# A change to a kernel

A Trainium2 kernel in raw Bass. Each change is traced through the code before it is run; then its result is given, and at the end why.

## The inputs

From the reference program:

~~~python
D_MODEL = 1024
BATCH = 1
SEQ = 256
DEPTH = 2
N_HEADS = 8
N_KV_HEADS = 2
HEAD_DIM = 64
ATTN_WIDTH = N_HEADS * HEAD_DIM
KV_WIDTH = N_KV_HEADS * HEAD_DIM
WINDOW = 128
ROT_DIM = HEAD_DIM // 4
ROPE_THETA = 500000.0
HGRN_HEADS = 4
HGRN_HEAD_DIM = 128
HGRN_WIDTH = HGRN_HEADS * HGRN_HEAD_DIM
CHUNK = 64
NORM_EPS = 1e-6
MASK_VALUE = -1e30
SPLITS = (ATTN_WIDTH, KV_WIDTH, KV_WIDTH, ATTN_WIDTH,
          HGRN_WIDTH, HGRN_WIDTH, HGRN_WIDTH, HGRN_WIDTH,
          D_MODEL, D_MODEL)
IN_WIDTH = 2 * ATTN_WIDTH + 2 * KV_WIDTH + 4 * HGRN_WIDTH + 2 * D_MODEL
DEPTH_2 = 1
N_ATT_HEADS = 8
ATT_WIDTH = N_ATT_HEADS * HEAD_DIM
Q_BLOCK = 128
CONV_WIDTH = 512
CONV_K = 3
N_GROUPS = 4
EXPERTS_PER_GROUP = 4
N_EXPERTS = N_GROUPS * EXPERTS_PER_GROUP
TOP_K_IN_GROUP = 2
D_EXPERT = 256
PLE_DIM = 256
EPS = 1e-6
NEG_INF = -1e30
PROJ_SIZES = (ATT_WIDTH, ATT_WIDTH, ATT_WIDTH, N_ATT_HEADS,
              CONV_WIDTH, CONV_WIDTH, CONV_WIDTH, D_MODEL, D_MODEL)
def setup_inputs(seed=0):
    out = dict(first_inputs(seed))
    for name, value in second_inputs(seed + 1).items():
        if name != "x":
            out[name + "_2"] = value
    return out
def setup_inputs(seed=0):
    import zlib
    import numpy as np
    out = dict(_drawn_inputs(seed))
    spreads = {}
    factors = {'attn_sinks': 8.0,
     'lb_logits': 6.515,
     'q_norm_g_2': 3.968,
     'k_norm_g_2': 4.785,
     'b_rg_2': 3.176,
     'b_re_2': 21.435,
     'ple_norm_g_2': 6.364}
    for name, (base, spread) in spreads.items():
        noise = np.random.default_rng([zlib.crc32(name.encode()), seed]).standard_normal(out[name].shape)
        drawn = base * np.exp(spread * noise) if base else spread * noise
        out[name] = __import__('jax').numpy.asarray(drawn.astype(out[name].dtype))
    for name, factor in factors.items():
        out[name] = (out[name] * factor).astype(out[name].dtype)
    return out
~~~

## The kernel

This version passes the check below. Parts that the changes do not touch are left out, as marked.

~~~python
from contextlib import ExitStack
import numpy as np
import concourse.bass as bass
from concourse import mybir
F32 = mybir.dt.float32
F32R = mybir.dt.float32r
I32 = mybir.dt.int32
U8 = mybir.dt.uint8
ALU = mybir.AluOpType
ACT = mybir.ActivationFunctionType
AX = mybir.AxisListType.X
P = 128
TT = 2
D = 1024
HEAD = 64
KT = D // P
W = 512
RING = 3
# ... lines 19 to 23 left out
B1_COLS = dict(fh=1792, qh=1280, vh=2304, kv=512, q=0, z=768, g=2816, ga0=3328, ga1=3840, gb0=4352, gb1=4864)
def group_tiles(matrix, col, width, row_tiles):
    return [(matrix, k, 4, col, width) for k in range(0, row_tiles, 4)]
# ... lines 27 to 34 stand in the diff
B2_COLS = dict(q=0, k=512, v=1024, cc=2056, cu=2568, cb=1544, ga0=3080, ga1=3592, gb0=4104, gb1=4616)
# ... lines 36 to 43 stand in the diff
TM = T2 + NT2
EXPERTS = 16
# ... lines 46 to 63 left out
def slot_before(t):
    return t - RING if t < TM + RING else None if t == TM + RING else t - RING - 1
# ... lines 66 to 77 stand in the diff
        self.base = base
        self.first = first
        n = len(names)
        self.per = [(n + (p == first)) // 2 for p in range(2)]
    def turn(self, name, layer=0):
        i = self.names.index(name)
        pair = (self.first + i) % 2
        return pair, layer * self.per[pair] + self.base[pair] + i // 2 + 1
# ... lines 86 to 94 left out
AUX1 = Turns(JOBS1, [0, 1], 1)
AUX2 = Turns(JOBS2, [AUX1.base[p] + 2 * AUX1.per[p] for p in range(2)], 1)
MM1 = Turns(MM_GROUPS1, [0, 0], 0)
MM2 = Turns(GROUPS2, [2 * n for n in MM1.per], 0)
LAST1 = last_tiles(GROUPS1, B1_TILES, 0)
LAST2 = last_tiles(GROUPS2, B2_TILES, T2)
# ... lines 101 to 104 left out
for _c in COLS:
# ... lines 106 to 109 left out
def build(nc, A, out):
    ctx = ExitStack()
    with ctx:
        def sb(name, shape, dt=F32):
            return ctx.enter_context(nc.sbuf_tensor("sb_" + name, shape, dt))
        def sem(name):
            return ctx.enter_context(nc.semaphore(name))
# ... lines 117 to 121 left out
        hT_hi = sb("hT_hi", [P, KT, TT * P], F32R)
        hT_lo = sb("hT_lo", [P, KT, TT * P], F32R)
        aT_hi = sb("aT_hi", [P, 4, TT * P], F32R)
        aT_lo = sb("aT_lo", [P, 4, TT * P], F32R)
# ... lines 126 to 128 left out
        ga = sb("ga", [P, KT, TT * P])
        gb = sb("gb", [P, KT, TT * P])
# ... lines 131 to 208 left out
        E = [xm[:, 0:1024], xm[:, 1024:2048]]
# ... lines 210 to 245 left out
        def part(first, *shape):
# ... lines 247 to 261 left out
        by_size, minus_at, order, before = part(582, 4), part(586, 4), part(590, 4), part(594, 4)
# ... lines 263 to 268 left out
        mm = [ctx.enter_context(nc.psum_tensor(f"mm{i}", [P, 1024], F32)) for i in range(2)]
        aux = [ctx.enter_context(nc.psum_tensor(f"aux{i}", [P, 1024], F32)) for i in range(2)]
        last_out = [mm[0][:, 0:W], mm[0][:, W:W + W // 2], mm[1][:, 0:W // 2]]
        raw_loaded = [sem(f"raw_loaded{i}") for i in range(RING + 1)]
        hi_split, lo_split, tile_done = sem("hi_split"), sem("lo_split"), sem("tile_done")
        mm_free = [sem(f"mm_free{i}") for i in range(2)]
        aux_ready = [sem(f"aux_ready{i}") for i in range(2)]
        aux_free = [sem(f"aux_free{i}") for i in range(2)]
# ... lines 277 to 280 left out
        hT_hi_ready, hT_lo_ready = sem("hT_hi_ready"), sem("hT_lo_ready")
        names = ("ident_ready", "iota_ready", "amask_ready", "cols_ready", "setup_pe", "lb_in", "lb_exp",
                 "rope_in", "rope_sin", "layer_cols", "gain_now", "r_ready", "diag_ready", "qh_scaled",
# ... lines 284 to 290 stand in the diff
                 "pT_lo_ready", "xT_ready", "x_hi_ready", "x_lo_ready", "router_ready", "shift_ready", "exp_ready",
                 "ffn_gain_in", "iota_done", "consts_ready", "ghot_ready", "rank_ready", "total_ready", "order_ready", "at_ready", "order_chain", "pick_ready", "slot_diag_ready",
# ... lines 293 to 297 left out
        S = {n: sem(n) for n in names}
# ... lines 299 to 317 left out
                engine.dma_start(dst, src).then_inc(loaded, 16)
# ... lines 319 to 325 stand in the diff
            def load(t, halves, sofar):
                sp.wait_ge(lo_split, sofar + 1)
                sp.sem_inc(S["load_begun"], 1)
                (dst, src), second = halves
                if t % NT1 in (0, 1):
                    sp.dma_start(dst, src).then_inc(S["half_loaded%d" % (t % NT1)], 16)
                    sp.sem_inc(raw_loaded[slot(t)], 16)
# ... lines 333 to 335 left out
            def halves(t, tile, layer=None):
# ... lines 337 to 485 left out
        def _(pe):
# ... lines 487 to 521 left out
            def group_T(tiles, first, sofar, acts, turn, acts_wait=None, between=None, mid=None, first_half=None):
                pair, value = turn
                pe.wait_ge(mm_free[pair], value)
                for j in range(len(tiles)):
                    def body(parts):
                        for k in range(4):
                            if first_half is not None and j == 0 and k == 2:
                                pe.wait_ge(lo_split, sofar + (RING + 1))
                            if mid is not None and j == 0 and k == 2:
                                mid()
                            if first_half is not None and j == 1 and k == 0:
                                pe.wait_ge(S["half_lo"], first_half + 1)
                            if first_half is not None and j == 1 and k == 2:
                                pe.wait_ge(lo_split, sofar + (RING + 2))
                            if first_half is not None and j == 0 and k < 2:
                                if k == 0:
                                    first_products(mm[pair], parts, acts, acts_wait, first_half)
                                continue
                            if acts_wait is not None:
                                acts_wait(j * 4 + k)
                            for c in range(4):
                                last = products_T(mm[pair][:, c * 256:(c + 1) * 256], parts, k, c,
                                                  [a[:, j * 4:j * 4 + 4] for a in acts],
                                                  j == 0 and k == 0 and c % 2 == 0, j == len(tiles) - 1 and k == 3)
                        return last
# ... lines 547 to 553 stand in the diff
                for j, tile in enumerate(tiles):
                    nk, n = tile[2], tile[4]
                    if j == 0:
                        pe.wait_ge(free[pair], value)
                    def body(parts):
                        for k in range(nk):
                            if first_half is not None and k == 0:
# ... lines 561 to 567 stand in the diff
                            for tt in range(TT):
                                last = products(banks[pair][:, tt * W:tt * W + n], lhs, j * 4 + k, tt,
                                                [q[:, k, :] for q in parts], j == 0 and k == 0,
                                                j == n_tiles - 1 and k == nk - 1)
                        return last
                    use_tile(first + j, sofar + j, body, n, nk * n, first_half)
                    if between is not None:
                        between(j)
            def begin(turn):
                pair, value = turn
                pe.wait_ge(aux_free[pair], value)
                return aux[pair]
            def end(turn, last):
                last.then_inc(aux_ready[turn[0]], 1)
            def transposes(turn, blocks):
                ps = begin(turn)
                for i, b in enumerate(blocks):
                    last = pe.transpose(ps[:, i * P:(i + 1) * P], b, ident[:])
                end(turn, last)
            def x_transposes(turn, h, halves):
# ... lines 588 to 593 stand in the diff
                for tt in range(TT):
                    last = pe.matmul(ps[:, tt * P:(tt + 1) * P], ones[:], diag[:, tt, :], start=True, stop=True)
                end(turn, last)
            hT, aT, bT = (hT_hi, hT_lo), (aT_hi, aT_lo), (bT_hi, bT_lo)
            def hT_part(use):
                def wait(k):
                    pe.wait_ge(hT_lo_ready, use * KT + (k + 1))
                return wait
# ... lines 602 to 642 left out
            def keep_busy(times):
                for i in range(times):
                    pe.matmul(aux[0][:, 0:P], ident[:], ident[:], start=True, stop=True)
# ... lines 646 to 653 left out
            for L in range(2):
                def job(name):
                    return AUX1.turn(name, L)
# ... lines 657 to 703 left out
                def col_transposes():
                    if L == 0:
                        pe.wait_ge(in_rows, 16 * 9)
                        pe.transpose(mm[1][:, W:W + N_COLS], colrows, ident[0:N_COLS, 0:N_COLS]).then_inc(S["setup_pe"], 1)
                after = {0: [col_transposes], 1: [lambda: spread_r(job("RB"), L + 1)], 6: [lambda: level("pair")], 7: [lambda: level(2)], 8: [lambda: level(3)],
                         9: [lambda: level(4)], 10: [q_transposes, k_transposes],
                         11: [lambda: scores(0), lambda: level(5)], 12: [lambda: scores(1)],
                         13: [lambda: p_transposes(job("P0"), 0, L), lambda: level(6)],
                         14: [lambda: pvs(0), lambda: scores(2)],
                         15: [lambda: p_transposes(job("P1"), 1, L), lambda: level(7)],
# ... lines 714 to 719 stand in the diff
                        for f in after.get(first + j, ()):
                            f()
# ... lines 722 to 728 stand in the diff
                         first_half=L * 2 + 1 if i == 0 else None)
# ... lines 730 to 745 stand in the diff
            def job(name):
                return AUX2.turn(name)
# ... lines 748 to 774 left out
            def p2_transposes():
                pe.wait_ge(in_p, 16)
                transposes(job("PT"), [p_tok[:, tt, c * P:(c + 1) * P] for c in range(2) for tt in range(TT)])
            after = {1: [forget_logits], 3: [lambda: spread_r(job("RB"), 3)], 4: [q2_transposes],
                     5: [k2_transposes],
                     6: [lambda: scores2(0)], 7: [lambda: scores2(1)], 8: [lambda: p_transposes(job("P0"), 0, 2)],
# ... lines 781 to 787 stand in the diff
                        f()
# ... lines 789 to 809 stand in the diff
                pe.wait_ge(S["xT_ready"], 4 * half + 4)
                if half == 0:
# ... lines 812 to 871 left out
            def up(s, part):
# ... lines 873 to 876 left out
                if part == 0:
                    if s == 1:
# ... lines 879 to 884 stand in the diff
                        if k < 3:
                            pe.wait_ge(S["quarter_lo"], 3 * part + k + 1)
# ... lines 887 to 897 left out
                last.then_inc(tile_done, 1)
# ... lines 899 to 907 left out
            def down(s):
# ... lines 909 to 912 left out
                lhs = bT if s % 2 else aT
# ... lines 914 to 974 left out
        def _(act):
# ... lines 976 to 980 left out
            def link(ins):
                chain[0] += 1
                ins.then_inc(S["act_chain"], 1)
                act.wait_ge(S["act_chain"], chain[0])
            def release(ins, free, value, event):
                ins.then_inc(free, 1)
                act.wait_ge(free, value + 1)
                act.sem_inc(event, 1)
# ... lines 989 to 1007 left out
            def root():
                for tt in range(TT):
                    ins = act.activation(st[:, 6 + tt:7 + tt], st[:, 2 + tt:3 + tt], ACT.Sqrt, bias=st[:, 4 + tt:5 + tt],
                                         scale=1.0 / D)
                ins.then_inc(std_ready, 1)
            def split_T(turn, h, gains, use):
                pair, value = turn
                act.wait_ge(aux_ready[pair], value)
# ... lines 1016 to 1021 stand in the diff
                for i in range(n_heads):
# ... lines 1023 to 1026 left out
            def copy_out(dst, turn, width, event, func=ACT.Copy, **kw):
                pair, value = turn
                act.wait_ge(aux_ready[pair], value)
# ... lines 1030 to 1039 left out
            for L in range(2):
# ... lines 1041 to 1053 left out
                def sigmoids():
# ... lines 1055 to 1057 left out
                    act.activation(kTh[:], fT, ACT.Sigmoid, scale=-1.0).then_inc(S["sig_ready"], 1)
# ... lines 1059 to 1064 left out
                def mm_out(name, dst, event, func=ACT.Copy):
                    pair, value = MM1.turn(name, L)
                    act.wait_ge(S["r_ready"], L + 1)
                    act.wait_ge(tile_done, L * NT1 + (LAST1[name] + RING + 1))
                    for tt in range(TT):
                        ins = act.activation(dst[:, tt, :], mm[pair][:, tt * W:(tt + 1) * W], func, scale=r[:, tt:tt + 1])
                    release(ins, mm_free[pair], value, event)
# ... lines 1072 to 1080 stand in the diff
                    act.activation(logf, logf, ACT.Exp).then_inc(S["E_ready"], 1)
                def level_exp(j):
# ... lines 1083 to 1085 left out
                def kv_out():
                    pair, value = MM1.turn("kv", L)
                    act.wait_ge(S["k_taken"], L + 1)
                    for tt in range(TT):
                        ins = act.activation(v_sb[:, tt, :], mm[pair][:, tt * W + P:tt * W + 2 * P], ACT.Copy,
                                             scale=r[:, tt:tt + 1])
# ... lines 1092 to 1106 left out
                def hgrn_norm():
# ... lines 1108 to 1113 left out
                def b_split():
                    pair, value = AUX1.turn("BT", L)
                    act.wait_ge(aux_ready[pair], value)
                    act.activation(bT_hi[:, :, :].rearrange("p a b -> p (a b)"), aux[pair][:, :], ACT.Copy,
                                   scale=lcols[:, 8:9]).then_inc(S["bT_hi_ready"], 1)
# ... lines 1119 to 1121 left out
                def z_silu():
                    act.wait_ge(S["z_scaled"], L + 1)
                    act.activation(z[:, :, :], z[:, :, :], ACT.Silu).then_inc(S["z_ready"], 1)
                def T_out(dst, name, width, event, **kw):
                    copy_out(dst, AUX1.turn(name, L), width, event, **kw)
                steps = {
# ... lines 1128 to 1135 left out
                    13: [lambda: exps(1, L, 4), lambda: sink_exp(1, 4)],
                    14: [lambda: T_out(pT[:], "P0", 1024, S["pT_ready"]), lambda: level_exp(7), z_silu,
# ... lines 1138 to 1150 stand in the diff
                for i in range(1, NT1):
                    layer_hi(i + 2)
# ... lines 1153 to 1165 left out
            act.activation(by_half(wf_hi), wf_twice, ACT.Copy).then_inc(S["wf_hi_ready"], 1)
# ... lines 1167 to 1169 left out
            def second_root():
# ... lines 1171 to 1174 left out
                act.activation(st[:, 6:8], st[:, 0:2], ACT.Sqrt, bias=one[:, 0:1], scale=1.0 / D).then_inc(std_ready, 1)
            def v_out():
                pair, value = MM2.turn("v")
                act.wait_ge(tile_done, LAST2["v"] + RING + 1)
# ... lines 1179 to 1187 stand in the diff
                act.activation(f_exp, f_exp, ACT.Ln, bias=one[:, 1:2]).then_inc(S["f_exp"], 1)
            def head_norm(i, name):
                pair, value = MM2.turn(name)
                act.wait_ge(tile_done, LAST2[name] + RING + 1)
                act.wait_ge(S["r_ready"], 4)
                for tt in range(TT):
                    ins = act.activation(E[0][:, tt * W:(tt + 1) * W], mm[pair][:, tt * W:(tt + 1) * W], ACT.Square,
                                         scale=r[:, tt:tt + 1])
# ... lines 1196 to 1201 left out
            def split_out(dst, name, width, event):
                pair, value = AUX2.turn(name)
                act.wait_ge(aux_ready[pair], value)
                act.activation(dst, aux[pair][:, 0:width], ACT.Copy).then_inc(event, 1)
            def unit_high(u):
                pair, value = AUX2.turn(f"V{u}")
                act.wait_ge(aux_ready[pair], value)
                act.activation(unit_of(aT_hi, u), unit_psum(aux[pair], u), ACT.Copy).then_inc(S["aT_hi_ready"], 1)
            def y_split():
                act.wait_ge(S["y_ready"], 1)
                act.activation(bT_hi[:, :, :].rearrange("p a b -> p (a b)"), kTh[:], ACT.Copy).then_inc(S["bT_hi_ready"], 1)
            steps = {
# ... lines 1214 to 1216 left out
                6: [v_out,
                    lambda: T_out(kT2[:], "KT", S["kT_ready"], scale=cols[:, COL_AT["k_gain"]:COL_AT["k_gain"] + 1])],
                7: [lambda: exps(0, 2, 8)],
                8: [lambda: exps(1, 2, 4)],
# ... lines 1221 to 1231 stand in the diff
                act.wait_ge(raw_loaded[slot(t)], 32 * loads_of(t))
                if slot_before(t) is not None:
                    act.wait_ge(tile_done, RING + slot_before(t) + 1)
                else:
                    act.wait_ge(S["gather_ready"], 2)
                act.activation(his[slot(t)], raws[slot(t)], ACT.Copy).then_inc(hi_split, 1)
            def router_in(h):
                pair, value = AUX2.turn("R%d" % h)
                act.wait_ge(aux_ready[pair], value)
                for k in (0, 1):
                    act.activation(xT[:, 4 * h + k, :], aux[pair][:, k * 256:(k + 1) * 256], ACT.Copy,
                                   scale=gains_of("ffn_norm")[:, 4 * h + k:4 * h + k + 1]).then_inc(S["xT_ready"], 1)
# ... lines 1244 to 1277 left out
            for h in range(2):
# ... lines 1279 to 1284 left out
                for k in range(4):
                    act.activation(hT_hi[:, 4 * h + k, :], mm[h][:, k * 256:(k + 1) * 256], ACT.Copy,
                                   scale=ffn_gain[:, 4 * h + k:4 * h + k + 1]).then_inc(hT_hi_ready, 1)
# ... lines 1288 to 1351 left out
        def _(dve):
            chain = [0]
            def link(ins):
                chain[0] += 1
                ins.then_inc(S["dve_chain"], 1)
                dve.wait_ge(S["dve_chain"], chain[0])
            def release(ins, free, value, event=None):
                ins.then_inc(free, 1)
                dve.wait_ge(free, value + 1)
                if event is not None:
                    dve.sem_inc(event, 1)
            def tt_(out_, a, b, op):
                return dve.tensor_tensor(out_, a, b, op)
# ... lines 1365 to 1458 left out
            def softmax_in(u, n, turn, sinks):
# ... lines 1460 to 1475 left out
                if sinks is not None:
                    link(tt_(paired(ast[:, 3, a:a + nh]), hs, paired(ast[:, 1, a:a + nh]), ALU.add))
                    dve.sem_inc(S["sinkexp_in"], 1)
                dve.sem_inc(S["S_ready"], 1)
            def softmax_norm(u, n, sinks):
# ... lines 1481 to 1483 left out
                if sinks is not None:
                    dve.wait_ge(S["sinkexp_ready"], n * 3 + (u + 1))
                    link(tt_(ast[:, 2, a:a + nh], ast[:, 2, a:a + nh], ast[:, 4, a:a + nh], ALU.add))
                link(dve.reciprocal(ast[:, 0, a:a + nh], ast[:, 2, a:a + nh]))
# ... lines 1488 to 1504 stand in the diff
                cs = slice(c * W, (c + 1) * W)
                ins = tt_(x[:, :, cs], x[:, :, cs], banks[pair][:, :].rearrange("p (t n) -> p t n", t=TT), ALU.add)
                release(ins, free[pair], value)
# ... lines 1508 to 1510 left out
            for h in range(2):
                dve.wait_ge(in_x[h], 16)
                dve.sem_inc(x_ready, 1)
# ... lines 1514 to 1548 left out
            for L in range(2):
# ... lines 1550 to 1565 left out
                def by_feature_out(name, dst, event=None):
                    scaled(dst, MM1.turn(name, L), L * NT1 + (LAST1[name] + RING + 1), event)
# ... lines 1568 to 1619 left out
                def level_factors(j):
                    m = 1 << (j - 1)
                    e = E[j % 2 == 0]
                    dve.wait_ge(S["E_ready"], level_count(j, L))
                    def half(t, i):
                        return t.rearrange("p (n two m) -> p n two m", two=2, m=m)[:, :, i, :]
                    tt_(half(e, 0), half(e, 0), half(kTh[:, :], 0), ALU.mult)
                    tt_(half(e, 1), half(e, 1), half(qTh[:, :], 1), ALU.mult).then_inc(S["W_ready"], 1)
                def take_level(j):
                    pair, value = AUX1.turn(f"L{j}", L)
                    dve.wait_ge(aux_ready[pair], value)
                    dve.sem_inc(S["level_seen"], 1)
                    ins = dve.copy_predicated(acc[:, :].rearrange("p (i t) -> p i t", i=8),
                                              lmask[:, LEVELS.index(j):LEVELS.index(j) + 1, :].broadcast_to([P, 8, P]),
                                              aux[pair][:, :].rearrange("p (i t) -> p i t", i=8))
                    release(ins, aux_free[pair], value, S["acc_ready"] if j == 7 else None)
# ... lines 1636 to 1661 left out
                def hgrn_norm():
# ... lines 1663 to 1665 left out
                    dve.sem_inc(S["oss_ready"], 1)
# ... lines 1667 to 1674 left out
                def b_rest():
# ... lines 1676 to 1683 left out
                def a_rest():
                    dve.wait_ge(S["aT_hi_ready"], L + 1)
                    tt_(aT_lo[:, :, :], a_T, aT_hi[:, :, :].bitcast(F32), ALU.subtract).then_inc(S["aT_lo_ready"], 1)
                def wait_z():
                    dve.wait_ge(S["z_ready"], L + 1)
                def unit_in(u):
                    softmax_in(u, L, AUX1.turn(f"S{u}", L), sinks)
                def unit_norm(u):
                    softmax_norm(u, L, sinks)
                def unit_out(u):
                    pair, value = AUX1.turn(f"V{u}", L)
                    dve.wait_ge(aux_ready[pair], value)
                    ins = tt_(unit_of(a_T, u), unit_psum(aux[pair], u), unit_of(z, u), ALU.mult)
                    release(ins, aux_free[pair], value)
                    if u == 2:
                        dve.sem_inc(S["a_ready"], 1)
# ... lines 1700 to 1707 stand in the diff
                    6: [lambda: take_level("pair"), lambda: level_factors(2), lambda: level_diffs(3)],
                    8: [lambda: take_level(2), lambda: level_factors(3), k_rope, lambda: level_diffs(4)],
                    9: [lambda: take_level(3), lambda: level_factors(4)],
                    10: [lambda: level_diffs(5), lambda: take_level(4), q_rope], 11: [lambda: level_factors(5)],
                    12: [lambda: level_diffs(6), lambda: unit_in(0), lambda: take_level(5), lambda: level_factors(6),
                         lambda: unit_norm(0), lambda: by_feature_out("z", z_flat, S["z_scaled"])],
# ... lines 1714 to 1729 stand in the diff
                    30: [lambda: add_x(MM1.turn("o1", L), L * NT1 + (LAST1["o1"] + RING + 1), 1),
                         lambda: dve.sem_inc(x_ready, 1)],
# ... lines 1732 to 1742 left out
            tt_(by_half(wf_lo), wf_twice, by_half(wf_hi).bitcast(F32), ALU.subtract).then_inc(S["wf_lo_ready"], 1)
# ... lines 1744 to 1757 left out
            def by_feature_out(name, dst, event=None):
                scaled(dst, MM2.turn(name), LAST2[name] + RING + 1, event)
# ... lines 1760 to 1794 left out
                dve.wait_ge(tile_done, LAST2["cu"] + RING + 1)
# ... lines 1796 to 1812 left out
                dve.wait_ge(tile_done, LAST2["cb"] + RING + 1)
# ... lines 1814 to 1820 left out
            def a_rest(lo_, hi_, name, width, n, event):
                pair, value = AUX2.turn(name)
                dve.wait_ge(aux_ready[pair], value)
                dve.wait_ge(S["aT_hi_ready"], n)
                ins = tt_(lo_.rearrange("p a b -> p (a b)"), aux[pair][:, 0:width],
                          hi_.rearrange("p a b -> p (a b)").bitcast(F32), ALU.subtract)
                release(ins, aux_free[pair], value, event)
            def unit_in(u):
                softmax_in(u, 2, AUX2.turn(f"S{u}"), None)
            def unit_norm(u):
                softmax_norm(u, 2, None)
            def unit_rest(u):
                pair, value = AUX2.turn(f"V{u}")
# ... lines 1834 to 1841 stand in the diff
                7: [lambda: unit_in(0)], 8: [lambda: unit_in(1), lambda: unit_norm(0), lambda: by_feature_out("cc", E[1])],
# ... lines 1843 to 1856 stand in the diff
            }
            def router_in(h):
                pair, value = AUX2.turn("R%d" % h)
                dve.wait_ge(aux_ready[pair], value)
# ... lines 1861 to 1871 left out
            def constants():
# ... lines 1873 to 1876 left out
                ts_(group_id, iota1[:, 0:4], -1.0, ALU.add)
                link(dve.memset(below, 0.0))
                for i in range(1, 4):
                    ins = dve.memset(below[:, i, 0:i], 1.0)
                link(ins)
            steps[25] = [constants]
            for i in range(1, NT2 + 1):
                for f in steps.get(i, ()):
                    f()
                if T2 + i + 2 <= TM and i not in (1, 2, 4):
                    low(T2 + i + 2, 2048, T2 + i + 2)
            def split_low(t):
                dve.wait_ge(hi_split, t + RING + 1)
                tt_(los[slot(t)], raws[slot(t)], his[slot(t)].bitcast(F32), ALU.subtract).then_inc(lo_split, 1)
# ... lines 1891 to 1896 left out
            tt_(of_x(x_lo, 0), x_half(0), of_x(x_hi, 0).bitcast(F32), ALU.subtract).then_inc(S["x_lo_ready"], 1)
# ... lines 1898 to 1901 left out
                ins = dve.scalar_tensor_tensor(out=logits[:, tt, :], in0=aux[AUX2.turn("R0")[0]][:, tt * W:tt * W + 20],
                                               scalar=r[:, tt:tt + 1], in1=bias[:, 8:28], op0=ALU.mult, op1=ALU.add)
            link(ins)
            fives = logits.rearrange("p t (s f) -> p (t s) f", f=4)
            def places(rows, picked, over_, level_, counted_, hot_):
                n = rows.shape[1]
                own = rows.unsqueeze(3).broadcast_to([P, n, 4, 4])
                other = rows.unsqueeze(2).broadcast_to([P, n, 4, 4])
# ... lines 1910 to 2073 left out
    for name, value in inputs.items():
# ... lines 2075 to 2084 left out
~~~

## The check

Each version is built for the chip and then run in the instruction-level simulator with its race detector on. The run must end, and the outputs must be finite and agree with the reference within bounds. A version can fail by a data race, a semaphore race, a deadlock, NaN or inf, wrong values, a read of memory that it has not written, or a refusal by the build. The simulator fills memory that was never written with NaN and refuses most reads of bytes that still belong to an earlier tile.

## Change 1, to the kernel above

~~~diff
--- before.py
+++ after.py
@@ -27,8 +27,8 @@
 B1_TILES = []
 for _name, _col in B1_COLS.items():
     B1_TILES += group_tiles("w_in", _col, 256 if _name == "kv" else W, KT)
-for _m in ("w_up_attn", "w_up_hgrn"):
-    B1_TILES += group_tiles(_m, 0, W, 4) + group_tiles(_m, W, W, 4)
+for _c in (0, W):
+    B1_TILES += group_tiles("w_up_attn", _c, W, 4) + group_tiles("w_up_hgrn", _c, W, 4)
 B1_TILES += group_tiles("w_out", 0, W, KT) + group_tiles("w_out", W, W, KT)
 NT1 = len(B1_TILES)
 assert NT1 % RING == 0
@@ -36,8 +36,8 @@
 B2_TILES = []
 for _name, _col in B2_COLS.items():
     B2_TILES += group_tiles("w_in_2", _col, W, KT)
-for _m in ("w_out_conv_2", "w_out_att_2"):
-    B2_TILES += group_tiles(_m, 0, W, 4) + group_tiles(_m, W, W, 4)
+for _c in (0, W):
+    B2_TILES += group_tiles("w_out_conv_2", _c, W, 4) + group_tiles("w_out_att_2", _c, W, 4)
 B2_TILES += group_tiles("w_o_2", 0, W, KT) + group_tiles("w_o_2", W, W, KT)
 NT2 = len(B2_TILES)
 T2 = 2 * NT1
@@ -66,12 +66,12 @@
 def loads_of(t):
     return sum(slot(u) == slot(t) for u in range(t + 1))
 JOBS1 = ["N1", "RB", "Lpair", "L2", "L3", "L4", "QT", "KT", "S0", "L5", "S1", "P0", "L6", "V0", "S2", "P1", "L7",
-         "V1", "L8", "P2", "OH", "V2", "BT", "O0", "N0"]
-JOBS2 = ["N1", "FL", "RB", "QT", "KT", "S0", "S1", "P0", "V0", "S2", "P1", "V1", "P2", "V2", "PT",
+         "V1", "L8", "P2", "OH", "V2", "BT", "H0", "O0", "H1", "N0"]
+JOBS2 = ["N1", "FL", "RB", "QT", "KT", "S0", "S1", "P0", "V0", "S2", "P1", "V1", "P2", "V2", "H0", "PT", "H1",
          "R0", "R1"]
-GROUPS1 = list(B1_COLS) + ["a0", "a1", "b0", "b1", "o0", "o1"]
+GROUPS1 = list(B1_COLS) + ["a0", "b0", "a1", "b1", "o0", "o1"]
 MM_GROUPS1 = [n for n in GROUPS1 if n != "o0"]
-GROUPS2 = list(B2_COLS) + ["b0", "b1", "a0", "a1", "o0", "o1"]
+GROUPS2 = list(B2_COLS) + ["b0", "a0", "b1", "a1", "o0", "o1"]
 class Turns:
     def __init__(self, names, base, first):
         self.names = names
@@ -284,7 +284,7 @@
                  "fT_ready", "sig_ready", "log_ready", "kTh_ready", "qTh_ready",
                  "vh_ready", "D_ready", "k_taken", "q_taken", "E_ready", "W_ready", "acc_ready", "sc128_ready",
                  "qk_ready", "v_ready", "qT_ready", "kT_ready", "S_ready", "p_ready", "p_normed", "z_scaled", "sinkexp_in",
-                 "sinkexp_ready", "pT_ready", "z_ready", "g_ready", "gate_in", "gate_ready", "osq_ready", "oss_ready",
+                 "sinkexp_ready", "pT_ready", "z_ready", "g_ready", "gate_ready", "merged", "osq_ready", "oss_ready",
                  "ostd_ready", "b_ready", "bT_hi_ready", "bT_lo_ready", "a_ready", "aT_hi_ready", "aT_lo_ready",
                  "wf_zero", "wf_hi_ready", "wf_lo_ready", "f_bias_in", "f_abs", "f_exp", "cT_ready", "qsq_ready", "qss_ready",
                  "qstd_ready", "q2_ready", "y_ready", "x1_ready",
@@ -319,7 +319,7 @@
         def load_x(engine, h):
             c = slice(h * W, (h + 1) * W)
             engine.dma_start(x[:, :, c], A["x"].rearrange("(t p) d -> p t d", p=P)[:, :, c]).then_inc(in_x[h], 16)
-        def by_feature(t, c):
+        def by_half_of(t, c):
             return t[:, 4 * c:4 * c + 4, :].rearrange("p k t -> p (k t)")
         @block.sync
         def _(sp):
@@ -547,7 +547,7 @@
                     use_tile(first + j, sofar + j, body, W, first_half=first_half)
                     if between is not None:
                         between(j)
-            def group(tiles, first, sofar, lhs, turn, lhs_wait=None, between=None, mid=None, in_aux=False, first_half=None):
+            def group(tiles, first, sofar, lhs, turn, lhs_wait=None, between=None, mid=None, in_aux=False, first_half=None, mid_at=2):
                 pair, value = turn
                 banks, free = (aux, aux_free) if in_aux else (mm, mm_free)
                 n_tiles = len(tiles)
@@ -561,7 +561,7 @@
                                 pe.wait_ge(S["half_lo"], first_half + j)
                             if first_half is not None and k == 2:
                                 pe.wait_ge(lo_split, sofar + (RING + 1 + j))
-                            if mid is not None and j == 0 and k == 2:
+                            if mid is not None and j == 0 and k == mid_at:
                                 mid()
                             if lhs_wait is not None:
                                 lhs_wait(j * 4 + k)
@@ -588,6 +588,10 @@
                 if halves is not None:
                     pe.wait_ge(x_ready, halves)
                 transposes(turn, [x[:, tt, k * P:(k + 1) * P] for k in range(4 * h, 4 * h + 4) for tt in range(TT)])
+            def h_transposes(turn, n, halves, c):
+                pe.wait_ge(S["merged"], n)
+                mine = by_half_of(halves, c)
+                transposes(turn, [mine[:, tt * W + k * P:tt * W + (k + 1) * P] for k in range(4) for tt in range(TT)])
             def spread_r(turn, n):
                 pe.wait_ge(S["diag_ready"], n)
                 ps = begin(turn)
@@ -714,6 +718,7 @@
                          16: [lambda: pvs(1), lambda: level(8)],
                          17: [lambda: p_transposes(job("P2"), 2, L), hgrn_out],
                          18: [lambda: pvs(2)], 19: [b_transposes],
+                         24: [lambda: h_transposes(job("H0"), L * 2 + 1, gb, 0)],
                          28: [lambda: x_transposes(job("N0"), 0, L * 2 + 3)]}
                 def between_from(first):
                     def between(j):
@@ -722,7 +727,7 @@
                     return between
                 t = 0
                 for i, name in enumerate(GROUPS1[:11]):
-                    form = group_T if name in ("fh", "qh", "z", "ga0", "ga1", "gb0", "gb1") else group
+                    form = group_T if name in ("fh", "qh", "z") else group
                     form(B1_TILES[t:t + 2], t, L * NT1 + t, hT, MM1.turn(name, L),
                          hT_part(L * 2) if i == 0 else None, between_from(t),
                          (lambda: x_transposes(job("N1"), 1, L * 2 + 2)) if i == 0 else None,
@@ -730,16 +735,18 @@
                     if i == 0:
                         pe.wait_ge(S["cols_ready"], 1)
                     t += 2
-                for i, name in enumerate(("a0", "a1", "b0", "b1")):
+                for i, name in enumerate(("a0", "b0", "a1", "b1")):
                     if i == 0:
                         pe.wait_ge(S["aT_lo_ready"], L + 1)
-                    if i == 2:
+                    if i == 1:
                         pe.wait_ge(S["bT_lo_ready"], L + 1)
-                    group_T(B1_TILES[t:t + 1], t, L * NT1 + t, aT if i < 2 else bT, MM1.turn(name, L))
+                    group(B1_TILES[t:t + 1], t, L * NT1 + t, bT if i % 2 else aT, MM1.turn(name, L),
+                          between=between_from(t))
                     t += 1
                 for i, name in enumerate(("o0", "o1")):
                     group(B1_TILES[t:t + 2], t, L * NT1 + t, hT, AUX1.turn("O0", L) if i == 0 else MM1.turn(name, L),
-                          hT_part(L * 2 + 1) if i == 0 else None, between_from(t), in_aux=i == 0)
+                          hT_part(L * 2 + 1) if i == 0 else None, between_from(t),
+                          (lambda: h_transposes(job("H1"), L * 2 + 2, gb, 1)) if i == 0 else None, in_aux=i == 0, mid_at=3)
                     if i == 0:
                         pe.sem_inc(aux_ready[AUX1.turn("O0")[0]], 1)
                     t += 2
@@ -781,7 +788,7 @@
                      9: [lambda: pvs2(0), lambda: scores2(2)], 10: [lambda: p_transposes(job("P1"), 1, 2)],
                      11: [lambda: pvs2(1)], 12: [lambda: p_transposes(job("P2"), 2, 2)],
                      13: [lambda: pvs2(2)],
-                     23: [p2_transposes], 26: [lambda: x_transposes(job("R0"), 0, 7)]}
+                     22: [lambda: h_transposes(job("H0"), 5, ga, 0)], 23: [p2_transposes], 26: [lambda: x_transposes(job("R0"), 0, 7)]}
             def between_from(first):
                 def between(j):
                     for f in after.get(first + j, ()):
@@ -789,21 +796,21 @@
                 return between
             t = 0
             for i, name in enumerate(GROUPS2[:10]):
-                form = group if name in ("q", "k", "v") else group_T
+                form = group_T if name in ("cc", "cu", "cb") else group
                 form(B2_TILES[t:t + 2], T2 + t, T2 + t, hT, MM2.turn(name), hT_part(4) if i == 0 else None,
                      between_from(t), (lambda: x_transposes(job("N1"), 1, 6)) if i == 0 else None,
                      first_half=5 if i == 0 else None)
                 t += 2
-            for i, name in enumerate(("b0", "b1", "a0", "a1")):
+            for i, name in enumerate(("b0", "a0", "b1", "a1")):
                 if i == 0:
                     pe.wait_ge(S["bT_lo_ready"], 3)
-                if i == 2:
+                if i == 1:
                     pe.wait_ge(S["aT_lo_ready"], 5)
-                group_T(B2_TILES[t:t + 1], T2 + t, T2 + t, bT if i < 2 else aT, MM2.turn(name), between=between_from(t))
+                group(B2_TILES[t:t + 1], T2 + t, T2 + t, aT if i % 2 else bT, MM2.turn(name), between=between_from(t))
                 t += 1
             for i, name in enumerate(("o0", "o1")):
                 group(B2_TILES[t:t + 2], T2 + t, T2 + t, hT, MM2.turn(name), hT_part(5) if i == 0 else None,
-                      between_from(t))
+                      between_from(t), (lambda: h_transposes(job("H1"), 6, ga, 1)) if i == 0 else None, mid_at=3)
                 t += 2
             logits_at = aux[AUX2.turn("R0")[0]]
             def router(half):
@@ -879,6 +886,8 @@
                         pe.wait_ge(S["slots_taken"], 1)
                     if s >= 2:
                         pe.wait_ge(S["hid_ready"], s - 1)
+                if s == 0 and part == 0:
+                    keep_busy(8)
                 for k in range(4):
                     if s == 0:
                         pe.wait_ge(hT_lo_ready, 6 * KT + 4 * part + k + 1)
@@ -1016,6 +1025,13 @@
                 for k in range(4):
                     act.activation(hT_hi[:, 4 * h + k, :], aux[pair][:, k * 256:(k + 1) * 256], ACT.Copy,
                                    scale=gains[:, 4 * h + k:4 * h + k + 1]).then_inc(hT_hi_ready, 1)
+            def split_H(turn, c):
+                pair, value = turn
+                act.wait_ge(aux_ready[pair], value)
+                for j in range(2):
+                    k = 4 * c + 2 * j
+                    act.activation(hT_hi[:, k:k + 2, :].rearrange("p k t -> p (k t)"), aux[pair][:, j * W:(j + 1) * W], ACT.Copy
+                                   ).then_inc(hT_hi_ready, 2)
             def exps(u, n, n_heads):
                 act.wait_ge(S["S_ready"], n * 3 + (u + 1))
                 w = 1024 // n_heads
@@ -1072,9 +1088,9 @@
                 def qh_silu():
                     act.wait_ge(S["qh_scaled"], L + 1)
                     act.activation(qTh[:], qTh[:], ACT.Silu).then_inc(S["qTh_ready"], 1)
-                def gate(n, half):
-                    act.wait_ge(S["gate_in"], L * 4 + n)
-                    act.activation(half, half, ACT.Sigmoid).then_inc(S["gate_ready"], 1)
+                def gate(name, gates):
+                    dst = by_half_of(gates, int(name[2])).rearrange("p (t n) -> p t n", t=TT)
+                    mm_out(name, dst, S["gate_ready"], ACT.Sigmoid)
                 def pair_exp():
                     act.wait_ge(S["D_ready"], level_count("pair", L))
                     act.activation(fT, logf, ACT.Exp, scale=-1.0)
@@ -1138,13 +1154,14 @@
                          lambda: mm_out("g", g, S["g_ready"], ACT.Silu)],
                     15: [lambda: level_exp(8), lambda: exps(2, L, 4), lambda: sink_exp(2, 4)],
                     16: [lambda: T_out(pT[:], "P1", 1024, S["pT_ready"]),
-                         lambda: gate(1, by_feature(ga, 0))],
+                         lambda: gate("ga0", ga)],
                     17: [lambda: T_out(sc128[:], "L8", 512, S["sc128_ready"])],
                     18: [lambda: T_out(pT[:], "P2", 1024, S["pT_ready"]), hgrn_norm,
-                         lambda: gate(2, by_feature(ga, 1))],
-                    20: [b_split, lambda: gate(3, by_feature(gb, 0))],
+                         lambda: gate("ga1", ga)],
+                    20: [b_split, lambda: gate("gb0", gb)],
                     21: [a_split],
-                    22: [lambda: gate(4, by_feature(gb, 1))],
+                    22: [lambda: gate("gb1", gb)],
+                    24: [lambda: split_H(AUX1.turn("H0", L), 0)], 26: [lambda: split_H(AUX1.turn("H1", L), 1)],
                     29: [lambda: act.wait_ge(S["gain_now"], L + 2), lambda: split_T(AUX1.turn("N0", L), 0, gain, L * 2 + 2),
                          lambda: squares(0, L * 2 + 3)],
                 }
@@ -1179,9 +1196,14 @@
                 for tt in range(TT):
                     ins = act.activation(vh[:, tt, :], mm[pair][:, tt * W:(tt + 1) * W], ACT.Copy, scale=r[:, tt:tt + 1])
                 release(ins, mm_free[pair], value, S["vh_ready"])
-            def gate(n, half):
-                act.wait_ge(S["gate_in"], 8 + n)
-                act.activation(half, half, ACT.Sigmoid).then_inc(S["gate_ready"], 1)
+            def gate(name, gates):
+                pair, value = MM2.turn(name)
+                act.wait_ge(tile_done, LAST2[name] + RING + 1)
+                dst = by_half_of(gates, int(name[2]))
+                for tt in range(TT):
+                    ins = act.activation(dst[:, tt * W:(tt + 1) * W], mm[pair][:, tt * W:(tt + 1) * W], ACT.Sigmoid,
+                                         scale=r[:, tt:tt + 1])
+                release(ins, mm_free[pair], value, S["gate_ready"])
             def forget_exp():
                 act.wait_ge(S["f_abs"], 1)
                 link(act.activation(f_exp, f_exp, ACT.Exp, scale=-1.0))
@@ -1221,11 +1243,12 @@
                 9: [lambda: T_out(pT[:], "P0", S["pT_ready"])], 10: [lambda: unit_high(0), lambda: exps(2, 2, 4)],
                 11: [lambda: T_out(pT[:], "P1", S["pT_ready"])], 12: [lambda: unit_high(1)],
                 13: [lambda: T_out(pT[:], "P2", S["pT_ready"]), y_split],
-                14: [lambda: unit_high(2), lambda: gate(1, by_feature(ga, 0))],
-                16: [lambda: gate(2, by_feature(ga, 1))],
-                18: [lambda: gate(3, by_feature(gb, 0))],
-                20: [lambda: gate(4, by_feature(gb, 1))],
-                24: [lambda: split_out(aT_hi[:, 2:4, :].rearrange("p a b -> p (a b)"), "PT", 512, S["aT_hi_ready"])],
+                14: [lambda: unit_high(2), lambda: gate("ga0", ga)],
+                16: [lambda: gate("ga1", ga)],
+                18: [lambda: gate("gb0", gb)],
+                20: [lambda: gate("gb1", gb)],
+                22: [lambda: split_H(AUX2.turn("H0"), 0)],
+                24: [lambda: split_H(AUX2.turn("H1"), 1), lambda: split_out(aT_hi[:, 2:4, :].rearrange("p a b -> p (a b)"), "PT", 512, S["aT_hi_ready"])],
                 27: [lambda: router_in(0), lambda: x_high(0), lambda: squares(0, 7), lambda: root_table()],
             }
             def hi_late(t):
@@ -1488,17 +1511,26 @@
                 p = s_ring[:, u % 2, :].rearrange("p (h k) -> p h k", h=nh)
                 tt_(p, p, ast[:, 0, a:a + nh].unsqueeze(2).broadcast_to([P, nh, 1024 // nh]), ALU.mult
                     ).then_inc(S["p_normed"], 1)
-            def merge(turn, done, gate, c, other=None, use=None):
+            def merge(turn, done, gate, c, n, other=None):
                 pair, value = turn
                 dve.wait_ge(tile_done, done)
-                mine = by_feature(gate, c)
+                dve.wait_ge(S["gate_ready"], n)
+                mine = by_half_of(gate, c)
                 ins = tt_(mine, mine, mm[pair][:, :], ALU.mult)
                 release(ins, mm_free[pair], value)
                 if other is not None:
-                    link(tt_(mine, mine, by_feature(other, c), ALU.add))
-                    dve.tensor_copy(by_feature(hT_hi, c), mine).then_inc(hT_hi_ready, 4)
-                    dve.wait_ge(hT_hi_ready, use * KT + (4 * c + 4))
-                    tt_(by_feature(hT_lo, c), mine, by_feature(hT_hi, c).bitcast(F32), ALU.subtract).then_inc(hT_lo_ready, 4)
+                    link(tt_(mine, mine, by_half_of(other, c), ALU.add))
+                    dve.sem_inc(S["merged"], 1)
+            def rest_H(turn, c, use):
+                pair, value = turn
+                dve.wait_ge(aux_ready[pair], value)
+                for j in range(2):
+                    k = 4 * c + 2 * j
+                    dve.wait_ge(hT_hi_ready, use * KT + (k + 2))
+                    tt_(hT_lo[:, k:k + 2, :].rearrange("p k t -> p (k t)"), aux[pair][:, j * W:(j + 1) * W],
+                        hT_hi[:, k:k + 2, :].rearrange("p k t -> p (k t)").bitcast(F32), ALU.subtract).then_inc(hT_lo_ready, 2)
+                dve.wait_ge(hT_lo_ready, use * KT + (4 * c + 4))
+                dve.sem_inc(aux_free[pair], 1)
             def add_x(turn, done, c, banks=mm, free=mm_free):
                 pair, value = turn
                 dve.wait_ge(tile_done, done)
@@ -1700,8 +1732,10 @@
                 def next_gain():
                     link(dve.tensor_copy(gain[:].unsqueeze(1), gains_all[:, L + 1:L + 2, :]))
                     dve.sem_inc(S["gain_now"], 1)
-                def merged(name, gate, c, other=None):
-                    merge(MM1.turn(name, L), L * NT1 + (LAST1[name] + RING + 1), gate, c, other, L * 2 + 1)
+                def merged(name, gate, c, n, other=None):
+                    merge(MM1.turn(name, L), L * NT1 + (LAST1[name] + RING + 1), gate, c, L * 4 + n, other)
+                def rest_half(c):
+                    rest_H(AUX1.turn("H%d" % c, L), c, L * 2 + 1)
                 steps = {
                     2: [f_clamp], 3: [key_gate], 4: [scan, pair_diffs, lambda: by_feature_out("qh", qTh[:], S["qh_scaled"])],
                     5: [pair_factors, lambda: level_diffs(2)],
@@ -1714,16 +1748,14 @@
                     13: [lambda: unit_in(1)],
                     14: [lambda: levels(7), lambda: unit_norm(1)],
                     15: [lambda: level_diffs(8), wait_z, lambda: unit_out(0), lambda: unit_in(2)],
-                    16: [lambda: take_level(7), lambda: level_factors(8),
-                         lambda: by_feature_out("ga0", by_feature(ga, 0), S["gate_in"]), lambda: unit_norm(2)],
+                    16: [lambda: take_level(7), lambda: level_factors(8), lambda: unit_norm(2)],
                     17: [lambda: unit_out(1)],
-                    18: [hgrn_norm, lambda: by_feature_out("ga1", by_feature(ga, 1), S["gate_in"])],
+                    18: [hgrn_norm],
                     19: [lambda: unit_out(2)],
-                    20: [b_rest, lambda: by_feature_out("gb0", by_feature(gb, 0), S["gate_in"])],
-                    21: [a_rest], 22: [lambda: by_feature_out("gb1", by_feature(gb, 1), S["gate_in"])],
-                    23: [lambda: dve.wait_ge(S["gate_ready"], L * 4 + 4), lambda: merged("a0", ga, 0)],
-                    24: [lambda: merged("a1", ga, 1)],
-                    25: [lambda: merged("b0", gb, 0, ga)], 26: [lambda: merged("b1", gb, 1, ga)],
+                    20: [b_rest], 21: [a_rest],
+                    23: [lambda: merged("a0", ga, 0, 1)], 24: [lambda: merged("b0", gb, 0, 3, ga)],
+                    25: [lambda: merged("a1", ga, 1, 2), lambda: rest_half(0)],
+                    26: [lambda: merged("b1", gb, 1, 4, ga)], 27: [lambda: rest_half(1)],
                     28: [lambda: add_x(AUX1.turn("O0", L), L * NT1 + (LAST1["o0"] + RING + 1), 0, aux, aux_free),
                          lambda: dve.sem_inc(x_ready, 1), next_gain],
                     29: [lambda: rest_T(AUX1.turn("N0", L), 0, gain, L * 2 + 2)],
@@ -1834,8 +1866,10 @@
                 dve.wait_ge(S["aT_hi_ready"], 3 + u)
                 ins = tt_(unit_of(aT_lo, u), unit_psum(aux[pair], u), unit_of(aT_hi, u).bitcast(F32), ALU.subtract)
                 release(ins, aux_free[pair], value, S["aT_lo_ready"])
-            def merged(name, gate, c, other=None):
-                merge(MM2.turn(name), LAST2[name] + RING + 1, gate, c, other, 5)
+            def merged(name, gate, c, n, other=None):
+                merge(MM2.turn(name), LAST2[name] + RING + 1, gate, c, 8 + n, other)
+            def rest_half(c):
+                rest_H(AUX2.turn("H%d" % c), c, 5)
             steps = {
                 1: [lambda: low(T2 + 3, 2048, T2 + 3), second_r], 2: [lambda: low(T2 + 4, 2048, T2 + 4), lambda: head_norm(0, "q", a_tok[:, :, :].rearrange("p a b -> p (a b)"))],
                 4: [lambda: take_rB(AUX2.turn("RB")), forget_gate, lambda: low(T2 + 6, 2048, T2 + 6), lambda: head_norm(1, "k", k2[:, :])], 5: [forget_sums],
@@ -1843,14 +1877,11 @@
                 9: [lambda: unit_norm(1)],
                 10: [lambda: unit_rest(0), lambda: unit_in(2), make_u],
                 11: [conv, lambda: unit_norm(2)], 12: [lambda: unit_rest(1)], 13: [conv_gate],
-                14: [lambda: unit_rest(2), lambda: by_feature_out("ga0", by_feature(ga, 0), S["gate_in"])],
-                16: [lambda: by_feature_out("ga1", by_feature(ga, 1), S["gate_in"])],
-                18: [lambda: by_feature_out("gb0", by_feature(gb, 0), S["gate_in"])],
-                20: [lambda: by_feature_out("gb1", by_feature(gb, 1), S["gate_in"])],
-                21: [lambda: dve.wait_ge(S["gate_ready"], 12), lambda: merged("b0", gb, 0)],
-                22: [lambda: merged("b1", gb, 1)], 23: [lambda: merged("a0", ga, 0, gb)],
-                24: [lambda: merged("a1", ga, 1, gb),
-                     lambda: a_rest(aT_lo[:, 2:4, :], aT_hi[:, 2:4, :], "PT", 512, 6, S["pT_lo_ready"])],
+                14: [lambda: unit_rest(2)],
+                21: [lambda: merged("b0", gb, 0, 3)], 22: [lambda: merged("a0", ga, 0, 1, gb)],
+                23: [lambda: merged("b1", gb, 1, 4), lambda: rest_half(0)],
+                24: [lambda: merged("a1", ga, 1, 2, gb)],
+                25: [lambda: rest_half(1), lambda: a_rest(aT_lo[:, 2:4, :], aT_hi[:, 2:4, :], "PT", 512, 6, S["pT_lo_ready"])],
                 26: [lambda: add_x(MM2.turn("o0"), LAST2["o0"] + RING + 1, 0), lambda: dve.sem_inc(x_ready, 1)],
                 27: [lambda: router_in(0), lambda: x_low(0)],
                 28: [lambda: add_x(MM2.turn("o1"), LAST2["o1"] + RING + 1, 1), lambda: dve.sem_inc(x_ready, 1)],
~~~

### Trace

1. The diff, in order.
- Tile lists: B1 becomes a0, b0, a1, b1 (tiles 22 to 25), with o0 at 26, 27 and o1 at 28, 29. B2 becomes b0, a0, b1, a1 (20 to 23), with o0 at 24, 25 and o1 at 26, 27.
- JOBS1 and JOBS2 gain H0 and H1. GROUPS1 and GROUPS2 are reordered.
- Semaphore `gate_in` goes and `merged` comes. `by_feature` is renamed `by_half_of`.
- `group` gains `mid_at`. `h_transposes` is new: PE reads gb or ga and writes an aux pair.
- ga/gb groups and a/b groups change from `group_T` to `group`. H0 sits in `between`, H1 in the `mid` of o0.
- `keep_busy(8)` is added in `up`, writing `aux[0][:, 0:P]`.
- ACT: `split_H` writes hT_hi; the gates now read mm directly and release mm_free.
- DVE: `merge` waits on gate_ready and signals `merged`; `rest_H` writes hT_lo and frees aux. Both step tables change, and the second gains a key 25.

2. Turns. JOBS1 has 27 names with first=1. H0 is index 23 (pair 0), O0 24 (pair 1), H1 25 (pair 0), N0 26 (pair 1). `per` gives 13 for pair 0 and 14 for pair 1, matching the odd and even indices. JOBS2 has 19 names: H0 14 (pair 1), PT 15 (pair 0), H1 16 (pair 1), R0 17 (pair 0), R1 18 (pair 1). PE issue order is H0 after tile 22, PT after 23, H1 inside 24, R0 after 26, so the order agrees with the names.

3. Gate layout. `by_half_of(gates, c)` is 1024 wide and is viewed as (t n) with n=512. `group` writes `banks[pair][:, tt * W:tt * W + n]`, one 2 KiB bank per tt, with tokens on partitions. The scale `r[:, tt:tt + 1]` is therefore per token. The a and b products use the same layout, so `merge` multiplies matching elements.

4. Transposed layout. `h_transposes` takes block (k, tt) from `tt * W + k * P` and places it at (2k+tt)*128. `split_H` reads `j * W`, which is features k=2j and 2j+1 at 256 tokens each. Two chunks of hT_hi match it. ScalarE and VectorE may read PSUM, and the outputs are SBUF.

5. Could hT be overwritten while PE still reads it for gb1? H0 follows tile 24 on PE, and the Trainium skill's TensorE page says matmuls complete in program order. `aux_ready` from the last transpose thus covers tiles 20 and 21; ACT and DVE both wait for it.

6. Layer 1 waits, L=0. Merges: a0 at DVE step 23 waits tile 22 and gate_ready 1. b0 at 24 waits gate_ready 3 and raises merged to 1. PE's H0 after tile 24 waits merged 1. At step 25 DVE does a1, then `rest_half(0)` waits for aux_ready H0 and for hT_hi_ready 10 and 12 (use=1, KT=8), which `split_H` supplies in twos. The last wait is hT_lo_ready 12, then aux_free[0] rises. In o0, tile 26, k=0..2 need lo 9 to 11. At k=3 the mid waits merged 2, which DVE step 26 gives after tile 25. ACT step 26 then splits H1, and DVE step 27 runs `rest_half(1)`, raising lo to 16. Tile 27 needs 13 to 16. The chain runs forward.

7. mm_free in layer 1. a0 is index 11 on pair 1, after gb0 (9), freed by ACT step 20. b0 is index 12 on pair 0, after gb1, freed by ACT step 22 once tile 21 is done. Neither release waits on a tile that follows its own user. The printed parts show no circle. L=1 repeats it with use=3.

8. Second program, table walk. `use` is 5, so hT_lo_ready starts this use at 40. b0 at DVE step 21 waits tile 20 and gate_ready 11. a0 at 22 waits tile 21 and raises merged to 5. PE's H0 after tile 22 waits 5. ACT step 22 runs `split_H(..., 0)`: hi goes 42, 44. DVE step 23 does b1 and `rest_half(0)`: lo goes 42, 44. Step 24 does a1, raising merged to 6. PE in tile 24 at k=3 issues H1. ACT step 24 splits it: hi goes 46, 48.

9. Who raises lo past 44? The only call is in the new entry `25: [lambda: rest_half(1), lambda: a_rest(...)]`. Is that entry what the loop runs? After the dictionary closes, and after `def constants()`, the unchanged line stands: `steps[25] = [constants]`. It is an assignment, not an append, and it comes before `for i in range(1, NT2 + 1)` looks up `steps.get(i, ())`. Before the change the dictionary had no key 25, since PT's `a_rest` was in 24. Now both lambdas are discarded.

10. Consequence. DVE step 25 runs only `constants` and the lo split of tile T2+27. hT_lo_ready stays at 44 in this use. PE in o0, j=1, k=0 calls `lhs_wait(4)`, which is `pe.wait_ge(hT_lo_ready, 5 * KT + 5)`, i.e. 45. DVE step 26 calls `add_x` for o0 and waits on tile_done for tile 25, which PE is inside. So PE waits on DVE and DVE on PE. ACT raises only hT_hi_ready on the printed lines, and its later hi splits wait on tile_done. The later `hT_lo_ready` users (`6 * KT + ...`) belong to work behind this point on both queues.

11. Are further effects met earlier? PT's `pT_lo_ready` and the release of aux pair 0 are lost too, so R0 after tile 26 would block as well, but that lies behind tile 25.

12. `keep_busy(8)` writes aux[0], where router logits also live. The lines that read aux[0] before `up(0, 0)` are partly left out, so this is undecided. It is issued after the o0 group on PE and cannot be reached.

13. Could ga or gb be aliased by some view that ACT now overwrites early? They are separate `sb` tensors; views in lines 131 to 208 are left out, and nothing printed shows one.

14. Weighing. Layers 1 and 2 close on the printed lines. The overwritten table entry is certain on every schedule: half the hT_lo writes of the second merge never happen, and PE waits for 45 with the count at 44. The forecast is a deadlock in tile 25 of the second program.

Verdict before the run: it deadlocks (chance of passing: 3 in 100).

### Result

The version deadlocked.

~~~text
DeadlockException: Deadlock detected!
simulate(): machine quiescent with 57 timeline(s) still parked — deadlock:
  core 0 I-4287: parked on SemWait { wait: SyncWait { sync_type: semaphore, id: 125, ant_name: Some("hT_lo_ready"), wait_mode: sem_ge_imm, wait_value: Some(45), wait_reg: None }, receive_overhead_ns: 29 }
  core 0 I-4306: parked on Dev
~~~

## Trying a fix

Step 9 already found this fault. The parked wait, `hT_lo_ready` for 45, is `5 * KT + 5` in tile 25: `steps[25] = [constants]` discards `rest_half(1)`. The repair must keep both new lambdas and still run `constants`. The rest of the message is cut.

~~~diff
--- before.py
+++ after.py
@@ -1911,5 +1911,5 @@
                     ins = dve.memset(below[:, i, 0:i], 1.0)
                 link(ins)
-            steps[25] = [constants]
+            steps[25].append(constants)
             for i in range(1, NT2 + 1):
                 for f in steps.get(i, ()):
~~~

With the append, DVE step 25 raises `hT_lo_ready` from 44 to 48, frees aux pair 1 after H1 and pair 0 after PT, then runs `constants`. H1 depends only on tile 23's merge, so no circle returns. `constants` keeps its place after the merges, and now also follows H1's reads of ga. The main risk is `keep_busy(8)`, which writes `aux[0]` where the router logits live; the waits before it are partly left out. Chance of passing: 76 in 100.

The patched version passed the check.

The run confirms the append: the second program's merge and PT's `a_rest` now finish, though the patched version was not run on a chip. It cures the fault, adds no wait and gives up nothing of the change. The forecast's "H1 depends only on tile 23's merge" is false: `begin` also has `pe.wait_ge(aux_free[pair], value)`, which `rest_half(0)` satisfies after H0. The `keep_busy(8)` risk rested on left-out lines.

## Why change 1 failed

In Python, assigning to a dictionary key replaces the list stored there, while `append` keeps it; the loop looks up the table only afterwards. Before the change the table had no key 25, because PT's `a_rest` stood under 24, so the assignment lost nothing. The lost increments are absent from the program itself, so a chip would hang too; that is not run.

The trace in hindsight. Step 9 decided it, and step 10 gave the exact wait. Step 11's second loss, `pT_lo_ready` and the release of aux pair 0, has the same origin, and the patched version does not have it. Steps 12 and 13 rested on left-out lines. The patched version keeps `keep_busy(8)` and the ga/gb writes and passes, so the simulator objects to neither; this settles nothing about the chip. Steps 6 and 7 closed layers 1 and 2 on printed lines alone, and the deadlock in the second program agrees with them.

To carry over. When a change adds a key to a table of steps, search for later assignments to that same key, and check whether they append or replace. Then count the increments that remain against the next wait.
